# A change to a kernel

A Trainium2 kernel in Tile. Each change is traced through the code before it is run; then its result is given, and at the end why.

## The inputs

From the reference program:

~~~python
D_MODEL = 2048
BATCH = 1
SEQ = 256
DEPTH = 1
GRID_W = 64
CTX_LEN = 256
CONV_WIDTH = D_MODEL // 2
CONV_TAPS = 3
N_DIFF_HEADS = 8
DIFF_HEAD_DIM = 64
ATTN_WIDTH = N_DIFF_HEADS * 2 * DIFF_HEAD_DIM
ROPE_THETA = 10000.0
AXIS_ROT = DIFF_HEAD_DIM // 2
Q_BLOCK = 128
RMS_EPS = 1e-6
QK_SCALE = DIFF_HEAD_DIM ** -0.5
A_OFF = 0
Q_OFF = A_OFF + 4 * CONV_WIDTH
K_OFF = Q_OFF + ATTN_WIDTH
V_OFF = K_OFF + ATTN_WIDTH
ZB_OFF = V_OFF + ATTN_WIDTH
G_OFF = ZB_OFF + ATTN_WIDTH
PROJ_COLS = G_OFF + 2 * D_MODEL
kernel_name = "hybrid_shortconv_diffattn_dit_block"
_drawn_inputs = setup_inputs
def setup_inputs(seed: int = 0) -> dict:
    key = jax.random.key(seed)
    ks = jax.random.split(key, 14)
    f32 = jnp.float32
    x = jax.random.normal(ks[0], (BATCH, SEQ, D_MODEL), f32)
    c = jax.random.normal(ks[1], (BATCH, D_MODEL), f32)
    ctx = jax.random.normal(ks[2], (BATCH, CTX_LEN, D_MODEL), f32)
    c_ctx = jax.random.normal(ks[3], (D_MODEL,), f32)
    w_ada = jax.random.normal(ks[4], (DEPTH, D_MODEL, 3 * D_MODEL), f32) * (0.5 * D_MODEL ** -0.5)
    b_ada = jax.random.normal(ks[5], (DEPTH, 3 * D_MODEL), f32) * 0.01
    w_in = jax.random.normal(ks[6], (DEPTH, D_MODEL, PROJ_COLS), f32) * (D_MODEL ** -0.5)
    conv_w = jax.random.normal(ks[7], (DEPTH, CONV_TAPS, CONV_WIDTH), f32) * (CONV_TAPS ** -0.5)
    diff_lambda = jax.random.normal(ks[8], (DEPTH, 4, DIFF_HEAD_DIM), f32) * 0.1
    subln_w = 1.0 + 0.01 * jax.random.normal(ks[9], (DEPTH, 2 * DIFF_HEAD_DIM), f32)
    w_out_a = jax.random.normal(ks[10], (DEPTH, CONV_WIDTH, D_MODEL), f32) * (CONV_WIDTH ** -0.5)
    w_out_b = jax.random.normal(ks[11], (DEPTH, ATTN_WIDTH, D_MODEL), f32) * (ATTN_WIDTH ** -0.5)
    w_o = jax.random.normal(ks[12], (DEPTH, D_MODEL, D_MODEL), f32) * (D_MODEL ** -0.5)
    final_norm_w = 1.0 + 0.01 * jax.random.normal(ks[13], (D_MODEL,), f32)
    return {"x": x, "c": c, "ctx": ctx, "c_ctx": c_ctx, "w_ada": w_ada, "b_ada": b_ada,
            "w_in": w_in, "conv_w": conv_w, "diff_lambda": diff_lambda, "subln_w": subln_w,
            "w_out_a": w_out_a, "w_out_b": w_out_b, "w_o": w_o, "final_norm_w": final_norm_w}
def setup_inputs(seed=0):
    import zlib
    import numpy as np
    out = dict(_drawn_inputs(seed))
    spreads = {}
    factors = {'b_ada': 7.352, 'diff_lambda': 8.0, 'subln_w': 8.0, 'final_norm_w': 5.563}
    for name, (base, spread) in spreads.items():
        noise = np.random.default_rng([zlib.crc32(name.encode()), seed]).standard_normal(out[name].shape)
        drawn = base * np.exp(spread * noise) if base else spread * noise
        out[name] = __import__('jax').numpy.asarray(drawn.astype(out[name].dtype))
    for name, factor in factors.items():
        out[name] = (out[name] * factor).astype(out[name].dtype)
    return out
~~~

## The kernel

This version passes the check below. Lines that stand in the diff are not repeated here, as marked.

~~~python
import math
from contextlib import ExitStack
import numpy as np
import concourse.bass as bass
import concourse.tile as tile
from concourse import mybir
from concourse._compat import with_exitstack
F32 = mybir.dt.float32
F32R = mybir.dt.float32r
BF16 = mybir.dt.bfloat16
AF = mybir.ActivationFunctionType
ALU = mybir.AluOpType
AX = mybir.AxisListType
P = 128
D = 2048
T = 256
KT = D // P
GROUPS = [(0, 1), (1, 1), (2, 2), (4, 4), (8, 4), (12, 4)]
CONVW = 1024
NH = 8
HD = 64
A_XA, A_GB, A_GC, A_ZA = 0, 1024, 2048, 3072
Q_OFF, K_OFF, V_OFF, ZB_OFF, G_OFF = 4096, 5120, 6144, 7168, 8192
# ... lines 24 to 31 stand in the diff
    row = np.repeat(np.arange(rows, dtype=f), 64)
    col = np.tile(np.arange(64, dtype=f), rows)
    inv = np.power(f(10000.0), -np.arange(0, 32, 2, dtype=f) / f(32)).astype(f)
    ar, ac = row[:, None] * inv, col[:, None] * inv
    ang = np.concatenate([ar, ar, ac, ac], axis=-1).astype(f)
    cos, sin = np.cos(ang).astype(f), np.sin(ang).astype(f)
    sign = np.where((np.arange(64) % 32) < 16, f(-1), f(1))
    k = np.zeros((P, C_ALL), f)
    k[:, C_COS:C_COS + T] = np.concatenate([cos.T, cos.T], 0)
    k[:, C_SIN:C_SIN + T] = np.concatenate([(sin * sign).T, (sin * sign).T], 0)
# ... lines 42 to 78 stand in the diff
        s = sm.tile([P, width], F32, tag="rs_s", name=f"{name}_s")
        A.activation(s, v, AF.Sqrt)
        r = sm.tile([P, width], F32, tag="rs_r", name=f"{name}_r")
        V.reciprocal(r, s)
        t = sm.tile([P, width], F32, tag="rs_t", name=f"{name}_t")
        V.tensor_tensor(t, r, r, op=ALU.mult)
        V.tensor_tensor(t, t, v, op=ALU.mult)
        V.tensor_scalar(t, t, -0.5, 1.5, op0=ALU.mult, op1=ALU.add)
# ... lines 87 to 106 stand in the diff
        return xin
    def prepare_tokens(xin, s, t):
        junk = sm.tile([P, D], BF16, tag="b4", name=f"junk{s}{t}")
        ssq = sm.tile([P, 1], F32, tag="ssq", name=f"ssq{s}{t}")
        A.activation(junk, xin, AF.Square, accum_out=ssq)
# ... lines 112 to 175 stand in the diff
            for i in range(nk):
# ... lines 177 to 420 stand in the diff
    import concourse.bacc as _bacc
    from concourse.bass_utils import run_bass_kernel_spmd as _run
    nc = _bacc.Bacc("TRN2", target_bir_lowering=False, num_devices=1)
    arrays, args = {}, []
    given = {n: np.ascontiguousarray(inputs[n]) for n in _INS} | {"consts": shape_constants()}
    for name, a in given.items():
        arrays[f"in_{name}_dram"] = a
        args.append(nc.dram_tensor(f"in_{name}_dram", a.shape, mybir.dt.from_np(a.dtype), kind="ExternalInput").ap())
    args.append(nc.dram_tensor("out_0_dram", (1, T, D), F32, kind="ExternalOutput").ap())
    with tile.TileContext(nc) as tc:
        block_kernel(tc, *args)
    r = _run(nc, [arrays], core_ids=[0])
    return r.results[0]["out_0_dram"]
~~~

## The check

Each version is built for the chip and then run in the instruction-level simulator with its race detector on. The run must end, and the outputs must be finite and agree with the reference within bounds. A version can fail by a data race, a semaphore race, a deadlock, NaN or inf, wrong values, a read of memory that it has not written, or a refusal by the build. The simulator fills memory that was never written with NaN and refuses most reads of bytes that still belong to an earlier tile. Tile gives a tile its slot at its first write; tiles of one tag take their slots in the order in which the code first writes them, while other ready work may be reordered; a deadlock over slots is found when the kernel is built.

## Change 1, to the kernel above

~~~diff
--- before.py
+++ after.py
@@ -24,8 +24,11 @@
 EPS = 1e-6
 QK_SCALE = HD ** -0.5
 LAM_INIT = 0.8 - 0.6 * math.exp(0.0)
-C_COS, C_SIN, C_SEL, C_SELB, C_ID = 0, 256, 512, 514, 642
+C_ID, C_SEL, C_ONE, C_COS, C_SIN = 0, 128, 130, 258, 514
 C_ALL = 770
+RAWB, T1B = 6, 5
+AHEAD_RAW, AHEAD_SPLIT = 5, 3
+ATT0, ATTS = 1, 3
 def shape_constants():
     f = np.float32
     rows = T // 64
@@ -42,37 +45,113 @@
     p = np.arange(P)
     for s in range(2):
         k[:, C_SEL + s] = (p % 32 == s)
-    k[:, C_SELB:C_SELB + P] = (p % 32 == 0)[:, None]
+    k[:, C_ONE:C_ONE + P] = 1.0
     k[:, C_ID:C_ID + P] = np.eye(P, dtype=f)
     return k
 @with_exitstack
 def block_kernel(ctx: ExitStack, tc: tile.TileContext, x, c, cx, c_ctx, w_ada, b_ada, w_in, conv_w,
                  diff_lambda, subln_w, w_out_a, w_out_b, w_o, final_w, consts, out):
     nc = tc.nc
-    V, A = nc.vector, nc.scalar
+    V, A, G, E = nc.vector, nc.scalar, nc.gpsimd, nc.tensor
     one = ctx.enter_context(tc.tile_pool(name="one", bufs=1))
-    wp = ctx.enter_context(tc.tile_pool(name="wp", bufs=2))
+    wp = ctx.enter_context(tc.tile_pool(name="wp", bufs=4))
     sm = ctx.enter_context(tc.tile_pool(name="sm", bufs=2))
-    ps = ctx.enter_context(tc.tile_pool(name="ps", bufs=4, space=bass.MemoryType.PSUM))
-    pm = ctx.enter_context(tc.tile_pool(name="pm", bufs=2, space=bass.MemoryType.PSUM))
-    def bank(name="mm"):
-        return ps.tile([P, 512], F32, tag="mm", name=name)
-    def misc(name="misc"):
-        return pm.tile([P, 512], F32, tag="misc", name=name)
+    ps = ctx.enter_context(tc.tile_pool(name="ps", bufs=8, space=bass.MemoryType.PSUM))
+    def bank(name):
+        return ps.tile([P, 512], F32, tag="bank", name=name)
+    specs, made = {}, {}
+    def later(name, shape, tag, dtype=F32):
+        specs[name] = (shape, dtype, tag)
+        def get():
+            if name not in made:
+                made[name] = one.tile(shape, dtype, tag=tag, name=name)
+            return made[name]
+        return get
+    plan = []
+    def do(fn, *args):
+        plan.append((None, lambda _, fn=fn, args=args: fn(*args)))
+    def use(spec, fn):
+        plan.append((spec, fn))
+    def split(raw, hi, lo):
+        A.copy(hi, raw)
+        V.tensor_tensor(lo, raw, hi.bitcast(F32), op=ALU.subtract)
+    def piece(w, k0, nk, c0, name, dst=None):
+        return (w, k0, nk, c0, 512, name, True, dst)
+    def rawpiece(w, k0, nk, c0, width, name):
+        return (w, k0, nk, c0, width, name, False, None)
+    def run_plan(ahead_raw, ahead_split):
+        loads = [s for s, _ in plan if s is not None]
+        raws, parts = {}, {}
+        state = {"raw": 0, "split": 0}
+        def advance(done):
+            while True:
+                if state["split"] < min(len(loads), done + ahead_split) and state["split"] < state["raw"]:
+                    n = state["split"]
+                    w, k0, nk, c0, width, name, two, dst = loads[n]
+                    raw = raws.pop(n)
+                    if two:
+                        hi, lo = dst() if dst else (wp.tile([P, nk, 512], F32R, tag="hi", name=f"hi_{name}"),
+                                         wp.tile([P, nk, 512], F32R, tag="lo", name=f"lo_{name}"))
+                        split(raw, hi, lo)
+                        parts[n] = (hi, lo)
+                    else:
+                        parts[n] = raw
+                    state["split"] += 1
+                elif state["raw"] < min(len(loads), state["split"] + ahead_raw):
+                    n = state["raw"]
+                    w, k0, nk, c0, width, name, two, dst = loads[n]
+                    raw = wp.tile([P, nk, width], F32, tag="raw", name=f"raw_{name}", bufs=RAWB)
+                    nc.sync.dma_start(raw, w[k0 * P:(k0 + nk) * P, c0:c0 + width].rearrange("(k p) n -> p k n", p=P))
+                    raws[n] = raw
+                    state["raw"] += 1
+                else:
+                    return
+        n = 0
+        for spec, fn in plan:
+            if spec is None:
+                fn(None)
+            else:
+                advance(n)
+                fn(parts.pop(n))
+                n += 1
+        plan.clear()
     cst = one.tile([P, C_ALL], F32, name="cst")
     nc.sync.dma_start(cst, consts)
     cosT, sinT = cst[:, C_COS:C_COS + T], cst[:, C_SIN:C_SIN + T]
-    sel, selb = cst[:, C_SEL:C_SEL + 2], cst[:, C_SELB:C_SELB + P]
-    ident = cst[:, C_ID:C_ID + P]
+    sel, ident = cst[:, C_SEL:C_SEL + 2], cst[:, C_ID:C_ID + P]
+    H = one.tile([P, 2, KT, 2, T], F32R, name="H")
     NV = 105
-    vec = one.tile([P, P], F32, tag="h1", name="vec")
-    nc.sync.dma_start(vec[0:16, :], c.rearrange("b (k p) -> (b k) p", p=P))
-    nc.sync.dma_start(vec[16:32, :], c_ctx.rearrange("(k p) -> k p", p=P))
-    nc.sync.dma_start(vec[32:80, :], b_ada.rearrange("b (k p) -> (b k) p", p=P))
-    nc.sync.dma_start(vec[80:104, :], conv_w.rearrange("b t (k p) -> (b t k) p", p=P))
-    nc.sync.dma_start(vec[104:105, :], subln_w)
-    dl = one.tile([P, 4, HD], F32, tag="h0", name="dl")
-    nc.sync.dma_start(dl, diff_lambda.rearrange("b f d -> b (f d)").broadcast_to([P, 4 * HD]).rearrange("p (f d) -> p f d", d=HD))
+    vec = one.tile([P, P], F32, tag="vv0", name="vec")
+    nc.scalar.dma_start(vec[0:16, :], c.rearrange("b (k p) -> (b k) p", p=P))
+    nc.scalar.dma_start(vec[16:32, :], c_ctx.rearrange("(k p) -> k p", p=P))
+    nc.scalar.dma_start(vec[32:80, :], b_ada.rearrange("b (k p) -> (b k) p", p=P))
+    nc.scalar.dma_start(vec[80:104, :], conv_w.rearrange("b t (k p) -> (b t k) p", p=P))
+    nc.scalar.dma_start(vec[104:105, :], subln_w)
+    dl = one.tile([P, 4, HD], F32, tag="vv1", name="dl")
+    nc.scalar.dma_start(dl, diff_lambda.rearrange("b f d -> b (f d)").broadcast_to([P, 4 * HD])
+                        .rearrange("p (f d) -> p f d", d=HD))
+    vt_ps = bank("vt_ps")
+    E.transpose(vt_ps[:, :NV], vec[0:NV, :], ident[0:NV, 0:NV])
+    vt = one.tile([P, NV], F32, name="vt")
+    V.tensor_copy(vt, vt_ps[:, :NV])
+    bT, convT = vt[:, 32:80], vt[:, 80:104]
+    subT = one.tile([P, 1], F32, name="subT")
+    V.tensor_scalar(subT, vt[:, 104:105], 1.0 - LAM_INIT, None, op0=ALU.mult)
+    cT = one.tile([P, KT, 32], F32, name="cT")
+    G.memset(cT, 0.0)
+    csg = one.tile([P, 32], F32, name="csg")
+    A.activation(csg, vt[:, 0:32], AF.Sigmoid)
+    V.tensor_tensor(cT[:, :, 0:2].rearrange("p k s -> p s k"), vt[:, 0:32].rearrange("p (s k) -> p s k", s=2),
+                    csg.rearrange("p (s k) -> p s k", s=2), op=ALU.mult)
+    lam2 = one.tile([P, 2], F32, name="lam2")
+    lpr = sm.tile([P, 2, HD], F32, tag="b2", name="lpr")
+    V.tensor_tensor(lpr, dl.rearrange("p (a b) d -> p a b d", b=2)[:, :, 0, :],
+                    dl.rearrange("p (a b) d -> p a b d", b=2)[:, :, 1, :], op=ALU.mult)
+    V.tensor_reduce(lam2, lpr, AX.X, ALU.add)
+    A.activation(lam2, lam2, AF.Exp)
+    nlam = one.tile([P, 1], F32, name="nlam")
+    V.tensor_tensor(nlam, lam2[:, 1:2], lam2[:, 0:1], op=ALU.subtract)
+    V.tensor_scalar(nlam, nlam, -LAM_INIT, None, op0=ALU.add)
     def rstd_of(ssq, n, width, name):
         v = sm.tile([P, width], F32, tag="rs_v", name=f"{name}_v")
         V.tensor_scalar(v, ssq, 1.0 / n, EPS, op0=ALU.mult, op1=ALU.add)
@@ -87,20 +166,9 @@
         r2 = sm.tile([P, width], F32, tag="rs_r2", name=f"{name}_r2")
         V.tensor_tensor(r2, r, t, op=ALU.mult)
         return r2
-    lam2 = one.tile([P, 2], F32, name="lam2")
-    lpr = sm.tile([P, 2, HD], F32, tag="b2", name="lpr")
-    V.tensor_tensor(lpr, dl.rearrange("p (a b) d -> p a b d", b=2)[:, :, 0, :],
-                    dl.rearrange("p (a b) d -> p a b d", b=2)[:, :, 1, :], op=ALU.mult)
-    V.tensor_reduce(lam2, lpr, AX.X, ALU.add)
-    A.activation(lam2, lam2, AF.Exp)
-    nlam = one.tile([P, 1], F32, name="nlam")
-    V.tensor_tensor(nlam, lam2[:, 1:2], lam2[:, 0:1], op=ALU.subtract)
-    V.tensor_scalar(nlam, nlam, -LAM_INIT, None, op0=ALU.add)
-    XT0 = one.tile([P, KT, T], F32, tag="xt0", name="XT0")
-    XT1 = [one.tile([P, KT // 2, T], F32, tag=f"xt1{n}", name=f"XT1{n}") for n in "ab"]
-    H = [one.tile([P, KT, 2, T], F32R, tag=f"h{s}", name=f"H{s}") for s in range(2)]
+    XT = [one.tile([P, KT // 2, T], F32, tag=f"xt{n}", name=f"XT{n}") for n in range(4)]
     def xt(s, k, n):
-        return XT0[:, k:k + n, :] if s == 0 else XT1[k // 8][:, k % 8:k % 8 + n, :]
+        return XT[2 * s + k // 8][:, k % 8:k % 8 + n, :]
     def load_tokens(s, t):
         xin = one.tile([P, D], F32, tag=("kT", "vv")[s] + str(t), name=f"xin{s}{t}")
         nc.sync.dma_start(xin, (x, cx)[s][0, t * P:(t + 1) * P, :])
@@ -112,64 +180,41 @@
         r = rstd_of(ssq, D, 1, f"r{s}{t}")
         V.tensor_scalar(xin, xin, r, None, op0=ALU.mult)
         for g in range(KT // 4):
-            pt = misc(f"xt_{s}{t}{g}")
+            pt = bank(f"xt_{s}{t}{g}")
             for i in range(4):
                 k = g * 4 + i
-                nc.tensor.transpose(pt[:, i * P:(i + 1) * P], xin[:, k * P:(k + 1) * P], ident)
+                E.transpose(pt[:, i * P:(i + 1) * P], xin[:, k * P:(k + 1) * P], ident)
             A.copy(xt(s, g * 4, 4)[:, :, t * P:(t + 1) * P], pt.rearrange("p (k q) -> p k q", q=P))
-    for s in range(2):
-        for t in range(2):
-            prepare_tokens(load_tokens(s, t), s, t)
-    vt_ps = misc("vt_ps")
-    nc.tensor.transpose(vt_ps[:, :NV], vec[0:NV, :], ident[0:NV, 0:NV])
-    vt = one.tile([P, NV], F32, name="vt")
-    V.tensor_copy(vt, vt_ps[:, :NV])
-    bT = vt[:, 32:80]
-    convT = vt[:, 80:104]
-    subT = one.tile([P, 1], F32, name="subT")
-    V.tensor_scalar(subT, vt[:, 104:105], 1.0 - LAM_INIT, None, op0=ALU.mult)
-    cT = one.tile([P, KT, 32], F32, name="cT")
-    V.memset(cT, 0.0)
-    csg = one.tile([P, 32], F32, name="csg")
-    A.activation(csg, vt[:, 0:32], AF.Sigmoid)
-    V.tensor_tensor(cT[:, :, 0:2].rearrange("p k s -> p s k"), vt[:, 0:32].rearrange("p (s k) -> p s k", s=2),
-                    csg.rearrange("p (s k) -> p s k", s=2), op=ALU.mult)
-    def load_raw(w, r0, nk, c0, width, name):
-        raw = wp.tile([P, nk, width], F32, tag="raw", name=f"raw_{name}", bufs=3)
-        nc.sync.dma_start(raw, w[r0:r0 + nk * P, c0:c0 + width].rearrange("(k p) n -> p k n", p=P))
-        return raw
-    def split(raw, hi, lo):
-        A.copy(hi, raw)
-        V.tensor_tensor(lo, raw, hi.bitcast(F32), op=ALU.subtract)
-    def load_split(w, k0, nk, c0, name):
-        raw = load_raw(w, k0 * P, nk, c0, 512, name)
-        hi = wp.tile([P, nk, 512], F32R, tag="hi", name=f"hi_{name}")
-        lo = wp.tile([P, nk, 512], F32R, tag="lo", name=f"lo_{name}")
-        split(raw, hi, lo)
-        return hi, lo
     scT = one.tile([P, KT, 2], F32, name="scT")
     shT = one.tile([P, KT, 2], F32, name="shT")
-    def ada_rows(c0, width, name):
-        pa = misc(f"ada_{name}")
-        n = 2048 // width
-        for k in range(KT):
-            if k % n == 0:
-                raw = load_raw(w_ada[0], k * P, n, c0, width, f"ada_{name}{k}")
-            i = k % 4
-            nc.tensor.matmul(pa[32 * i:32 * i + 32, 0:width], cT[:, k, :], raw[:, k % n, :],
-                             start=k < 4, stop=k >= KT - 4)
-        row = sm.tile([P, width], F32, tag="b2", name=f"arow_{name}")
-        V.tensor_copy(row, pa[:, 0:width])
-        return row
-    def ada_cols(k0, nk, part):
-        row = ada_rows(part * D + k0 * P, nk * P, f"{part}_{k0}")
-        pt = misc(f"adat_{part}_{k0}")
-        for i in range(nk):
-            nc.tensor.matmul(pt[:, 2 * i:2 * i + 2], row[:, i * P:(i + 1) * P], sel, start=True, stop=True)
-        dst = (shT, scT)[part][:, k0:k0 + nk, :]
-        b = bT[:, part * KT + k0:part * KT + k0 + nk].unsqueeze(2).broadcast_to([P, nk, 2])
-        V.scalar_tensor_tensor(dst, pt[:, 0:2 * nk].rearrange("p (k s) -> p k s", s=2), float(part), b,
-                               op0=ALU.add, op1=ALU.add)
+    def ada_items(k0, nk, part):
+        width = nk * P
+        per = min(KT, 1024 // width)
+        box = {}
+        items = []
+        def fn(kk):
+            def f(raw):
+                if kk == 0:
+                    box["pa"] = bank(f"ada_{part}_{k0}")
+                pa = box["pa"]
+                for i in range(per):
+                    k = kk + i
+                    q = 32 * (k % 4)
+                    E.matmul(pa[q:q + 32, 0:width], cT[:, k, :], raw[:, i, :], start=k < 4, stop=k >= KT - 4)
+                if kk + per == KT:
+                    row = sm.tile([P, width], F32, tag="b2", name=f"arow_{part}_{k0}")
+                    V.tensor_copy(row, pa[:, 0:width])
+                    pt = bank(f"adat_{part}_{k0}")
+                    for i in range(nk):
+                        E.matmul(pt[:, 2 * i:2 * i + 2], row[:, i * P:(i + 1) * P], sel, start=True, stop=True)
+                    dst = (shT, scT)[part][:, k0:k0 + nk, :]
+                    b = bT[:, part * KT + k0:part * KT + k0 + nk].unsqueeze(2).broadcast_to([P, nk, 2])
+                    V.scalar_tensor_tensor(dst, pt[:, 0:2 * nk].rearrange("p (k s) -> p k s", s=2), float(part), b,
+                                           op0=ALU.add, op1=ALU.add)
+            return f
+        for kk in range(0, KT, per):
+            items.append((rawpiece(w_ada[0], kk, per, part * D + k0 * P, width, f"ada{part}_{k0}_{kk}"), fn(kk)))
+        return items
     def modulate(k0, nk):
         for s in range(2):
             hf = sm.tile([P, nk, T], F32, tag="b4", name=f"hf{k0}{s}")
@@ -177,244 +222,358 @@
                 k = k0 + i
                 V.tensor_scalar(hf[:, i, :], xt(s, k, 1)[:, 0, :], scT[:, k, s:s + 1], shT[:, k, s:s + 1],
                                 op0=ALU.mult, op1=ALU.add)
-            split(hf, H[s][:, k0:k0 + nk, 0, :], H[s][:, k0:k0 + nk, 1, :])
-    def cols_by_tokens(ps_out, hi, lo, i, cs, m, first, last):
-        full = m.rearrange("p a t -> p (a t)")
+            split(hf, H[:, s, k0:k0 + nk, 0, :], H[:, s, k0:k0 + nk, 1, :])
+    kT = [later(f"kT{j}", [P, 4, 2, T], f"kT{j}") for j in range(2)]
+    vv = [later(f"vv{j}", [P, 4, 512], f"vv{j}") for j in range(2)]
+    def add_into(dst, pb, first):
         if first:
-            nc.tensor.matmul(ps_out, hi[:, i, cs], full, start=True, stop=False)
-        nc.tensor.matmul(ps_out[:, T:2 * T], lo[:, i, cs], m[:, 0, :], start=False, stop=first and last)
-        if not first:
-            nc.tensor.matmul(ps_out, hi[:, i, cs], full, start=False, stop=last)
+            A.copy(dst, pb)
+        else:
+            V.tensor_tensor(dst, pb, dst, op=ALU.add)
+    def kv_items(k0, nk, j, is_v):
+        box = {}
+        per = min(nk, 2)
+        off = (V_OFF if is_v else K_OFF) + j * 512
+        def fn(kk):
+            def f(parts):
+                hi, lo = parts
+                for b in range(4):
+                    if kk == k0:
+                        box[b] = bank(f"{'kv'[is_v]}{k0}_{j}{b}")
+                    pb = box[b]
+                    for i in range(per):
+                        k = kk + i
+                        first, last = k == k0, k == k0 + nk - 1
+                        if is_v:
+                            ts = slice((b % 2) * P, (b % 2) * P + P)
+                            hh, hl = H[:, b // 2, k, 0, ts], H[:, b // 2, k, 1, ts]
+                            ops = ((hh, hi[:, i, :]), (hh, lo[:, i, :]), (hl, hi[:, i, :]))
+                        else:
+                            cs = slice(b * P, (b + 1) * P)
+                            mh, ml = H[:, :, k, 0, :], H[:, :, k, 1, :]
+                            ops = ((hi[:, i, cs], mh), (hi[:, i, cs], ml), (lo[:, i, cs], mh))
+                        for n, (l, r) in enumerate(ops):
+                            E.matmul(pb, l, r, start=first and n == 0, stop=last and n == 2)
+                    if kk + per == k0 + nk:
+                        add_into(vv[j]()[:, b, :] if is_v else kT[j]()[:, b].rearrange("p s t -> p (s t)"), pb, k0 == 0)
+            return f
+        return [(piece(w_in[0], kk, per, off, f"{'kv'[is_v]}{j}_{kk}"), fn(kk)) for kk in range(k0, k0 + nk, per)]
     def joined(pb, name, dst=None):
-        half = sm.tile([P, T], F32, tag="t1", bufs=5, name=f"half_{name}")
+        half = sm.tile([P, T], F32, tag="t1", bufs=T1B, name=f"half_{name}")
         A.copy(half, pb[:, T:2 * T])
-        full = sm.tile([P, T], F32, tag="t1", bufs=5, name=f"full_{name}") if dst is None else dst
+        full = sm.tile([P, T], F32, tag="t1", bufs=T1B, name=f"full_{name}") if dst is None else dst
         V.tensor_tensor(full, pb[:, 0:T], half, op=ALU.add)
         return full
-    def project(w, c0, nk, mov, evac, name):
-        pbs = [bank(f"{name}_{ct}") for ct in range(4)]
-        for kq in range(nk // 4):
-            hi, lo = load_split(w, kq * 4, 4, c0, f"{name}{kq}")
-            for ct in range(4):
-                for i in range(4):
-                    k = kq * 4 + i
-                    cols_by_tokens(pbs[ct], hi, lo, i, slice(ct * P, (ct + 1) * P), mov(k), k == 0, k == nk - 1)
-                if kq == nk // 4 - 1:
-                    evac(ct, pbs[ct])
+    def project_items(w, c0, nk, mov, evac, name):
+        box = {}
+        def fn(kk):
+            def f(parts):
+                hi, lo = parts
+                for ct in range(4):
+                    cs = slice(ct * P, (ct + 1) * P)
+                    if kk == 0:
+                        box[ct] = bank(f"{name}_{ct}")
+                    pb = box[ct]
+                    for i in range(2):
+                        k = kk + i
+                        m = mov(k)
+                        full = m.rearrange("p a t -> p (a t)")
+                        if k == 0:
+                            E.matmul(pb, hi[:, i, cs], full, start=True, stop=False)
+                        E.matmul(pb[:, T:2 * T], lo[:, i, cs], m[:, 0, :], start=False, stop=False)
+                        if k > 0:
+                            E.matmul(pb, hi[:, i, cs], full, start=False, stop=k == nk - 1)
+                    if kk + 2 == nk:
+                        evac(ct, pb)
+            return f
+        return [(piece(w, kk, 2, c0, f"{name}_{kk}"), fn(kk)) for kk in range(0, nk, 2)]
     def h_lat(k):
-        return H[0][:, k]
-    kT = [one.tile([P, 4, 2, T], F32, tag=f"kT{j}", name=f"kT{j}") for j in range(2)]
-    vv = [one.tile([P, 4, 512], F32, tag=f"vv{j}", name=f"vv{j}") for j in range(2)]
-    def keys(k0, nk, j):
-        hi, lo = load_split(w_in[0], k0, nk, K_OFF + j * 512, f"k{k0}{j}")
-        for ct in range(4):
-            for s in range(2):
-                pb = bank(f"k{k0}{j}{ct}{s}")
-                for i in range(nk):
-                    cols_by_tokens(pb, hi, lo, i, slice(ct * P, (ct + 1) * P), H[s][:, k0 + i], i == 0, i == nk - 1)
-                dst = kT[j][:, ct, 1 - s, :]
-                if k0 == 0:
-                    A.copy(dst, pb[:, T:2 * T])
-                else:
-                    V.tensor_tensor(dst, pb[:, T:2 * T], dst, op=ALU.add)
-                V.tensor_tensor(dst, pb[:, 0:T], dst, op=ALU.add)
-    def values(k0, nk, j):
-        hi, lo = load_split(w_in[0], k0, nk, V_OFF + j * 512, f"v{k0}{j}")
-        for tt in range(4):
-            s, t = 1 - tt // 2, tt % 2
-            pb = bank(f"v{k0}{j}{tt}")
-            for i in range(nk):
-                hh = H[s][:, k0 + i, 0, t * P:(t + 1) * P]
-                hl = H[s][:, k0 + i, 1, t * P:(t + 1) * P]
-                nc.tensor.matmul(pb, hl, hi[:, i, :], start=i == 0, stop=False)
-                nc.tensor.matmul(pb, hh, lo[:, i, :], start=False, stop=False)
-                nc.tensor.matmul(pb, hh, hi[:, i, :], start=False, stop=i == nk - 1)
-            dst = vv[j][:, tt, :]
-            if k0 == 0:
-                A.copy(dst, pb)
-            else:
-                V.tensor_tensor(dst, pb, dst, op=ALU.add)
+        return H[:, 0, k]
     def rope(dst, t, name):
-        sh = sm.tile([P, T], F32, tag="t1", bufs=5, name=f"rope_{name}")
+        sh = sm.tile([P, T], F32, tag="t1", bufs=T1B, name=f"rope_{name}")
         V.stream_shuffle(sh, t, [i ^ 16 for i in range(32)])
         V.tensor_tensor(sh, sh, sinT, op=ALU.mult)
         V.tensor_tensor(dst, t, cosT, op=ALU.mult)
         V.tensor_tensor(dst, dst, sh, op=ALU.add)
-    ada_cols(*GROUPS[0], 1)
-    ada_cols(*GROUPS[0], 0)
-    modulate(*GROUPS[0])
+    xins = {}
+    def token_load(s, t):
+        xins[s, t] = load_tokens(s, t)
+    for s in range(2):
+        for t in range(2):
+            token_load(s, t)
+    first_sc, first_sh = ada_items(*GROUPS[0], 1), ada_items(*GROUPS[0], 0)
+    for it in first_sc + first_sh:
+        use(*it)
+    for s in range(2):
+        for t in range(2):
+            do(prepare_tokens, xins[s, t], s, t)
+    do(modulate, *GROUPS[0])
     for n, g in enumerate(GROUPS):
-        more = n + 1 < len(GROUPS)
-        keys(*g, 0)
-        if more:
-            ada_cols(*GROUPS[n + 1], 1)
-        keys(*g, 1)
-        if more:
-            ada_cols(*GROUPS[n + 1], 0)
-            modulate(*GROUPS[n + 1])
-        values(*g, 0)
-        values(*g, 1)
-    for h in range(NH):
-        kl = kT[h // 4][:, h % 4, 1, :]
+        nxt = []
+        if n + 1 < len(GROUPS):
+            nxt = ada_items(*GROUPS[n + 1], 1) + ada_items(*GROUPS[n + 1], 0)
+        kk = kv_items(*g, 0, False) + kv_items(*g, 1, False)
+        per = -(-len(nxt) // len(kk))
+        for i, it in enumerate(kk):
+            use(*it)
+            for a in nxt[i * per:(i + 1) * per]:
+                use(*a)
+        if nxt:
+            do(modulate, *GROUPS[n + 1])
+        for it in kv_items(*g, 0, True) + kv_items(*g, 1, True):
+            use(*it)
+    def rope_k(h):
+        kl = kT[h // 4]()[:, h % 4, 0, :]
         rope(kl, kl, f"k{h}")
-    qT = one.tile([P, NH, T], F32, tag="xt1a", name="qT")
+    qT = later("qT", [P, NH, T], "xt0")
     def q_evac(j):
         def f(ct, pb):
             h = j * 4 + ct
-            rope(qT[:, h, :], joined(pb, f"q{h}"), f"q{h}")
+            rope(qT()[:, h, :], joined(pb, f"q{h}"), f"q{h}")
         return f
     for j in range(2):
-        project(w_in[0], Q_OFF + j * 512, KT, h_lat, q_evac(j), f"q{j}")
-    osb = one.tile([P, 2, NH, P], F32, tag="xt1b", name="osb")
-    def attention(h, t):
+        for n, it in enumerate(project_items(w_in[0], Q_OFF + j * 512, KT, h_lat, q_evac(j), f"q{j}")):
+            use(*it)
+            if n >= 2 and n % 2 == 0 or n == 7:
+                do(rope_k, j * 4 + min(n // 2 - 1, 3) + (n == 7))
+    def osb(t):
+        return qT().rearrange("p h (t e) -> p t h e", e=P)[:, t]
+    att = {}
+    def scores(h, t):
         n = f"{h}{t}"
-        sc = pm.tile([P, 2, 512], F32, tag="sc", name=f"sc{n}", bufs=1)
-        for m in range(2):
-            rows = slice(m * HD, (m + 1) * HD)
-            nc.tensor.matmul(sc[:, m, :], qT[rows, h, t * P:(t + 1) * P],
-                             kT[h // 4][rows, h % 4, :, :].rearrange("p s t -> p (s t)"), start=True, stop=True)
-        mx = sm.tile([P, 2], F32, tag="mx", name=f"mx{n}")
-        V.tensor_reduce(mx, sc, AX.X, ALU.max)
-        V.tensor_scalar(mx, mx, -QK_SCALE, None, op0=ALU.mult)
         e = sm.tile([P, 2, 512], F32, tag="b4", name=f"e{n}")
         sums = sm.tile([P, 2], F32, tag="sums", name=f"sums{n}")
+        mx = sm.tile([P, 2], F32, tag="mx", name=f"mx{n}")
         for m in range(2):
-            A.activation(e[:, m, :], sc[:, m, :], AF.Exp, bias=mx[:, m:m + 1], scale=QK_SCALE,
-                         accum_out=sums[:, m:m + 1])
+            sc = bank(f"sc{n}{m}")
+            rows = slice(m * HD, (m + 1) * HD)
+            E.matmul(sc, qT()[rows, h, t * P:(t + 1) * P], kT[h // 4]()[rows, h % 4, :, :].rearrange("p s t -> p (s t)"),
+                     start=True, stop=True)
+            V.tensor_reduce(mx[:, m:m + 1], sc, AX.X, ALU.max)
+            V.tensor_scalar(mx[:, m:m + 1], mx[:, m:m + 1], -QK_SCALE, None, op0=ALU.mult)
+            A.activation(e[:, m, :], sc, AF.Exp, bias=mx[:, m:m + 1], scale=QK_SCALE, accum_out=sums[:, m:m + 1])
         r = sm.tile([P, 2], F32, tag="rr", name=f"rr{n}")
         V.reciprocal(r, sums)
         V.tensor_scalar(r[:, 1:2], r[:, 1:2], nlam, None, op0=ALU.mult)
         V.tensor_scalar(e[:, 1, :], e[:, 1, :], r[:, 1:2], None, op0=ALU.mult)
         V.scalar_tensor_tensor(e[:, 0, :], e[:, 0, :], r[:, 0:1], e[:, 1, :], op0=ALU.mult, op1=ALU.add)
-        tp = misc(f"aT{n}")
+        att[h, t] = e
+    def probs_t(h, t):
+        n = f"{h}{t}"
+        e = att[h, t]
+        tp = bank(f"aT{n}")
         for kb in range(4):
-            nc.tensor.transpose(tp[:, kb * P:(kb + 1) * P], e[:, 0, kb * P:(kb + 1) * P], ident)
+            E.transpose(tp[:, kb * P:(kb + 1) * P], e[:, 0, kb * P:(kb + 1) * P], ident)
         aT = sm.tile([P, 4, P], F32, tag="b2", name=f"aT{n}")
         A.copy(aT, tp.rearrange("p (k q) -> p k q", q=P))
-        po = misc(f"o{n}")
+        att[h, t] = aT
+    def mix(h, t):
+        aT = att.pop((h, t))
+        po = bank(f"o{h}{t}")
         for kb in range(4):
-            nc.tensor.matmul(po[:, 0:P], aT[:, kb, :], vv[h // 4][:, kb, (h % 4) * P:(h % 4 + 1) * P], start=kb == 0, stop=kb == 3)
-        V.tensor_copy(osb[:, t, h, :], po[:, 0:P])
-    U = one.tile([P, 8, 2, T], F32R, tag="xt0", name="U")
-    mid = one.tile([P, 16, T], F32, tag="h1", name="mid")
-    ya_all, zs = mid[:, 0:8, :], mid[:, 8:16, :]
-    def conv_branch(j, between):
-        ya = ya_all[:, j * 4:j * 4 + 4, :]
+            E.matmul(po[:, 0:P], aT[:, kb, :], vv[h // 4]()[:, kb, (h % 4) * P:(h % 4 + 1) * P], start=kb == 0, stop=kb == 3)
+        V.tensor_copy(osb(t)[:, h, :], po[:, 0:P])
+    U = [later(f"U{j}", [P, 4, 2, T], f"xt{2 + j}", F32R) for j in range(2)]
+    ya_all = later("ya", [P, 8, T], "xt1")
+    def conv_items(j):
+        def ya(ct):
+            return ya_all()[:, j * 4 + ct, :]
         def xa(ct, pb):
-            joined(pb, f"xa{j}{ct}", ya[:, ct, :])
+            joined(pb, f"xa{j}{ct}", ya(ct))
         def gc(ct, pb):
             t = joined(pb, f"gc{j}{ct}")
-            u = sm.tile([P, T + 2], F32, tag="t1", bufs=5, name=f"u{j}{ct}")
+            u = sm.tile([P, T + 2], F32, tag="t1", bufs=T1B, name=f"u{j}{ct}")
             V.memset(u[:, 0:T + 2:T + 1], 0.0)
-            V.tensor_tensor(u[:, 1:T + 1], t, ya[:, ct, :], op=ALU.mult)
+            V.tensor_tensor(u[:, 1:T + 1], t, ya(ct), op=ALU.mult)
             w = [convT[:, tap * 8 + j * 4 + ct:tap * 8 + j * 4 + ct + 1] for tap in range(3)]
-            y = ya[:, ct, :]
+            y = ya(ct)
             V.tensor_scalar(y, u[:, 0:T], w[0], None, op0=ALU.mult)
             V.scalar_tensor_tensor(y, u[:, 1:T + 1], w[1], y, op0=ALU.mult, op1=ALU.add)
             V.scalar_tensor_tensor(y, u[:, 2:T + 2], w[2], y, op0=ALU.mult, op1=ALU.add)
         def gb(ct, pb):
             t = joined(pb, f"gb{j}{ct}")
-            V.tensor_tensor(ya[:, ct, :], t, ya[:, ct, :], op=ALU.mult)
+            V.tensor_tensor(ya(ct), t, ya(ct), op=ALU.mult)
         def za(ct, pb):
             t = joined(pb, f"za{j}{ct}")
-            sg = sm.tile([P, T], F32, tag="t1", bufs=5, name=f"zas{j}{ct}")
+            sg = sm.tile([P, T], F32, tag="t1", bufs=T1B, name=f"zas{j}{ct}")
             A.activation(sg, t, AF.Sigmoid)
             V.tensor_tensor(t, t, sg, op=ALU.mult)
-            V.tensor_tensor(ya[:, ct, :], t, ya[:, ct, :], op=ALU.mult)
-            split(ya[:, ct, :], U[:, j * 4 + ct, 0, :], U[:, j * 4 + ct, 1, :])
+            V.tensor_tensor(ya(ct), t, ya(ct), op=ALU.mult)
+            split(ya(ct), U[j]()[:, ct, 0, :], U[j]()[:, ct, 1, :])
+        items = []
         for off, f, nm in ((A_XA, xa, "xa"), (A_GC, gc, "gc"), (A_GB, gb, "gb"), (A_ZA, za, "za")):
-            project(w_in[0], off + j * 512, KT, h_lat, f, f"{nm}{j}")
-            between()
-    todo = [(h, t) for h in range(NH) for t in range(2)]
-    def some_attention():
-        for _ in range(2):
-            if todo:
-                attention(*todo.pop(0))
-    conv_branch(0, some_attention)
-    conv_branch(1, some_attention)
+            items += project_items(w_in[0], off + j * 512, KT, h_lat, f, f"{nm}{j}")
+        return items
+    units = [(h, t) for h in range(NH) for t in range(2)]
+    stages = {}
+    for n, u in enumerate(units):
+        for lag, f in ((0, scores), (2, probs_t), (3, mix)):
+            stages.setdefault(ATT0 + ATTS * n + lag, []).insert(0, (f, u))
+    for n, it in enumerate(conv_items(0) + conv_items(1)):
+        use(*it)
+        for f, u in stages.pop(n, []):
+            do(f, *u)
+    for n in sorted(stages):
+        for f, u in stages[n]:
+            do(f, *u)
+    zs = later("zs", [P, NH, T], "vv1")
     def zb_evac(j):
         def f(ct, pb):
             h = j * 4 + ct
             t = joined(pb, f"zb{h}")
-            sg = sm.tile([P, T], F32, tag="t1", bufs=5, name=f"zbs{h}")
+            sg = sm.tile([P, T], F32, tag="t1", bufs=T1B, name=f"zbs{h}")
             A.activation(sg, t, AF.Sigmoid)
-            V.scalar_tensor_tensor(zs[:, h, :], t, subT, sg, op0=ALU.mult, op1=ALU.mult)
+            V.scalar_tensor_tensor(zs()[:, h, :], t, subT, sg, op0=ALU.mult, op1=ALU.mult)
         return f
-    for j in range(2):
-        project(w_in[0], ZB_OFF + j * 512, KT, h_lat, zb_evac(j), f"zb{j}")
-    OB = [one.tile([P, 4, 2, T], F32R, tag=f"kT{j}", name=f"OB{j}") for j in range(2)]
-    for t in range(2):
+    OB = [later(f"OB{j}", [P, 4, 2, T], f"kT{j}", F32R) for j in range(2)]
+    def head_norm(t):
         sq = sm.tile([P, NH, P], F32, tag="b4", name=f"osq{t}")
-        V.tensor_tensor(sq, osb[:, t], osb[:, t], op=ALU.mult)
+        V.tensor_tensor(sq, osb(t), osb(t), op=ALU.mult)
         ssq = sm.tile([P, NH], F32, tag="ossq", name=f"ossq{t}")
         V.tensor_reduce(ssq, sq, AX.X, ALU.add)
         r = rstd_of(ssq, P, NH, f"ro{t}")
-        V.tensor_tensor(osb[:, t], osb[:, t], r.unsqueeze(2).broadcast_to([P, NH, P]), op=ALU.mult)
-    for h in range(NH):
-        tp = misc(f"oT{h}")
+        V.tensor_tensor(osb(t), osb(t), r.unsqueeze(2).broadcast_to([P, NH, P]), op=ALU.mult)
+    def head_out(h):
+        tp = bank(f"oT{h}")
         for t in range(2):
-            nc.tensor.transpose(tp[:, t * P:(t + 1) * P], osb[:, t, h, :], ident)
-        g = sm.tile([P, T], F32, tag="t1", bufs=5, name=f"og{h}")
-        V.tensor_tensor(g, tp[:, 0:T], zs[:, h, :], op=ALU.mult)
-        split(g, OB[h // 4][:, h % 4, 0, :], OB[h // 4][:, h % 4, 1, :])
-    M = one.tile([P, KT, 2, T], F32R, tag="h1", name="M")
-    gm = one.tile([P, 8, T], F32, tag="xt1b", name="gm")
-    gt, ms = gm[:, 0:4, :], gm[:, 4:8, :]
-    def merge(j):
+            E.transpose(tp[:, t * P:(t + 1) * P], osb(t)[:, h, :], ident)
+        g = sm.tile([P, T], F32, tag="t1", bufs=T1B, name=f"og{h}")
+        V.tensor_tensor(g, tp[:, 0:T], zs()[:, h, :], op=ALU.mult)
+        split(g, OB[h // 4]()[:, h % 4, 0, :], OB[h // 4]()[:, h % 4, 1, :])
+    for j in range(2):
+        for n, it in enumerate(project_items(w_in[0], ZB_OFF + j * 512, KT, h_lat, zb_evac(j), f"zb{j}")):
+            use(*it)
+            if j == 0 and n in (2, 4):
+                do(head_norm, n // 2 - 1)
+            if j == 1 and n in (1, 3, 5, 7):
+                do(head_out, n // 2)
+    M = H[:, 1]
+    gm = later("gm", [P, 8, T], "xt1")
+    def merge_items(j):
         def gate(ct, pb):
-            A.activation(gt[:, ct, :], joined(pb, f"g{j}{ct}"), AF.Sigmoid)
+            A.activation(gm()[:, ct, :], joined(pb, f"g{j}{ct}"), AF.Sigmoid)
         def first(ct, pb):
-            V.tensor_tensor(ms[:, ct, :], joined(pb, f"y{j}{ct}"), gt[:, ct, :], op=ALU.mult)
+            V.tensor_tensor(gm()[:, 4 + ct, :], joined(pb, f"y{j}{ct}"), gm()[:, ct, :], op=ALU.mult)
         def second(ct, pb):
             t = joined(pb, f"z{j}{ct}")
-            V.tensor_tensor(t, t, gt[:, ct, :], op=ALU.mult)
-            V.tensor_tensor(t, t, ms[:, ct, :], op=ALU.add)
+            V.tensor_tensor(t, t, gm()[:, ct, :], op=ALU.mult)
+            V.tensor_tensor(t, t, gm()[:, 4 + ct, :], op=ALU.add)
             split(t, M[:, j * 4 + ct, 0, :], M[:, j * 4 + ct, 1, :])
-        project(w_in[0], G_OFF + j * 512, KT, h_lat, gate, f"ga{j}")
-        project(w_out_a[0], j * 512, 8, lambda k: U[:, k], first, f"ya{j}")
-        project(w_in[0], G_OFF + D + j * 512, KT, h_lat, gate, f"gb{j}")
-        project(w_out_b[0], j * 512, 8, lambda k: OB[k // 4][:, k % 4], second, f"yb{j}")
-    gate_bc = one.tile([P, D], F32, tag="vv0", name="gate_bc")
-    fw = one.tile([P, D], F32, tag="vv1", name="fw")
-    def gate_rows(j):
-        row = ada_rows(2 * D + j * 512, 512, f"g{j}")
-        pg = misc(f"gbc{j}")
-        nc.tensor.matmul(pg, selb, row, start=True, stop=True)
-        gsl = gate_bc[:, j * 512:(j + 1) * 512]
-        V.tensor_tensor(gsl, pg, gsl, op=ALU.add)
-    nc.sync.dma_start(gate_bc, b_ada[:, 2 * D:3 * D].broadcast_to([P, D]))
-    nc.sync.dma_start(fw, final_w.unsqueeze(0).broadcast_to([P, D]))
+        return (project_items(w_in[0], G_OFF + j * 512, KT, h_lat, gate, f"ga{j}")
+                + project_items(w_out_a[0], j * 512, 8, lambda k: U[k // 4]()[:, k % 4], first, f"ya{j}")
+                + project_items(w_in[0], G_OFF + D + j * 512, KT, h_lat, gate, f"gb{j}")
+                + project_items(w_out_b[0], j * 512, 8, lambda k: OB[k // 4]()[:, k % 4], second, f"yb{j}"))
+    gate_bc = later("gate_bc", [P, D], "vv0")
+    fw = later("fw", [P, D], "xt0")
+    def load_rows():
+        nc.sync.dma_start(gate_bc(), b_ada[:, 2 * D:3 * D].broadcast_to([P, D]))
+        nc.sync.dma_start(fw(), final_w.unsqueeze(0).broadcast_to([P, D]))
+    do(load_rows)
+    ones = cst[:, C_ONE:C_ONE + P]
+    def gate_items(j):
+        box = {}
+        def fn(kk):
+            def f(raw):
+                if kk == 0:
+                    box["acc"] = sm.tile([P, 512], F32, tag="b2", name=f"gacc{j}")
+                acc = box["acc"]
+                for i in range(2):
+                    cs = cT[:, kk + i, 0:1]
+                    if kk + i == 0:
+                        V.tensor_scalar(acc, raw[:, i, :], cs, None, op0=ALU.mult)
+                    else:
+                        V.scalar_tensor_tensor(acc, raw[:, i, :], cs, acc, op0=ALU.mult, op1=ALU.add)
+                if kk + 2 == KT:
+                    pg = bank(f"gbc{j}")
+                    E.matmul(pg, ones, acc, start=True, stop=True)
+                    gsl = gate_bc()[:, j * 512:(j + 1) * 512]
+                    V.tensor_tensor(gsl, pg, gsl, op=ALU.add)
+            return f
+        return [(rawpiece(w_ada[0], kk, 2, 2 * D + j * 512, 512, f"gate{j}_{kk}"), fn(kk)) for kk in range(0, KT, 2)]
     for j in range(4):
-        merge(j)
-        gate_rows(j)
-    yo = [one.tile([P, D], F32, tag=("xt1a", "h0")[t], name=f"yo{t}") for t in range(2)]
-    ssq = [one.tile([P, 4], F32, name=f"fssq{t}") for t in range(2)]
+        gi = gate_items(j)
+        for n, it in enumerate(merge_items(j)):
+            use(*it)
+            if j == 0 and n in (1, 3, 5, 7):
+                do(head_out, 4 + n // 2)
+            if n % 3 == 2:
+                use(*gi.pop(0))
+        assert not gi
+    yo = [later(f"yo{t}", [P, D], ("xt1", "vv1")[t]) for t in range(2)]
+    fss = [one.tile([P, 4], F32, name=f"fssq{t}") for t in range(2)]
+    def load_residual(t):
+        nc.sync.dma_start(yo[t](), x[0, t * P:(t + 1) * P, :])
     for t in range(2):
-        nc.sync.dma_start(yo[t], x[0, t * P:(t + 1) * P, :])
-    for j in range(4):
+        do(load_residual, t)
+    def out_mm(pb, t, k, hi, lo, i):
+        ts = slice(t * P, (t + 1) * P)
+        hh, hl = M[:, k, 0, ts], M[:, k, 1, ts]
+        for n, (l, r) in enumerate(((hh, hi), (hh, lo), (hl, hi))):
+            E.matmul(pb, l, r[:, i, :], start=k == 0 and n == 0, stop=k == KT - 1 and n == 2)
+    def out_evac(pb, j, t):
         cs = slice(j * 512, (j + 1) * 512)
-        pbs = [bank(f"f{j}{t}") for t in range(2)]
-        for kq in range(4):
-            hi, lo = load_split(w_o[0], kq * 4, 4, j * 512, f"o{j}{kq}")
-            for t in range(2):
-                ts = slice(t * P, (t + 1) * P)
-                for i in range(4):
-                    k = kq * 4 + i
-                    nc.tensor.matmul(pbs[t], M[:, k, 1, ts], hi[:, i, :], start=k == 0, stop=False)
-                    nc.tensor.matmul(pbs[t], M[:, k, 0, ts], lo[:, i, :], start=False, stop=False)
-                    nc.tensor.matmul(pbs[t], M[:, k, 0, ts], hi[:, i, :], start=False, stop=k == KT - 1)
-        for t in range(2):
-            g = sm.tile([P, 512], F32, tag="b2", name=f"fg{j}{t}")
-            V.tensor_tensor(g, pbs[t], gate_bc[:, cs], op=ALU.mult)
-            V.tensor_tensor(yo[t][:, cs], yo[t][:, cs], g, op=ALU.add)
-            A.activation(g, yo[t][:, cs], AF.Square, accum_out=ssq[t][:, j:j + 1])
-            V.tensor_tensor(yo[t][:, cs], yo[t][:, cs], fw[:, cs], op=ALU.mult)
-    for t in range(2):
+        g = sm.tile([P, 512], F32, tag="b2", name=f"fg{j}{t}")
+        V.tensor_tensor(g, pb, gate_bc()[:, cs], op=ALU.mult)
+        V.tensor_tensor(yo[t]()[:, cs], yo[t]()[:, cs], g, op=ALU.add)
+        A.activation(g, yo[t]()[:, cs], AF.Square, accum_out=fss[t][:, j:j + 1])
+        V.tensor_tensor(yo[t]()[:, cs], yo[t]()[:, cs], fw()[:, cs], op=ALU.mult)
+    def out_items(j):
+        box = {}
+        def fn(kk):
+            def f(parts):
+                hi, lo = parts
+                for t in range(2):
+                    if kk == 0:
+                        box[t] = bank(f"f{j}{t}")
+                    for i in range(2):
+                        out_mm(box[t], t, kk + i, hi, lo, i)
+                    if kk + 2 == KT:
+                        out_evac(box[t], j, t)
+            return f
+        return [(piece(w_o[0], kk, 2, j * 512, f"o{j}_{kk}"), fn(kk)) for kk in range(0, KT, 2)]
+    def finish(t):
         tot = sm.tile([P, 1], F32, tag="ssq", name=f"ftot{t}")
-        V.tensor_reduce(tot, ssq[t], AX.X, ALU.add)
+        V.tensor_reduce(tot, fss[t], AX.X, ALU.add)
         r = rstd_of(tot, D, 1, f"rf{t}")
-        V.tensor_scalar(yo[t], yo[t], r, None, op0=ALU.mult)
-        nc.sync.dma_start(out[0, t * P:(t + 1) * P, :], yo[t])
+        for q in range(4):
+            cs = slice(q * 512, (q + 1) * 512)
+            if q % 2:
+                A.mul(yo[t]()[:, cs], yo[t]()[:, cs], r)
+            else:
+                V.tensor_scalar(yo[t]()[:, cs], yo[t]()[:, cs], r, None, op0=ALU.mult)
+            nc.sync.dma_start(out[0, t * P:(t + 1) * P, cs], yo[t]()[:, cs])
+    def last_items(j):
+        hi_all = H[:, 0].rearrange("p k a t -> p k (a t)")
+        held = []
+        pb = [None, None]
+        def fn(kk):
+            def f(parts):
+                held.append((kk, parts))
+                if kk == 0:
+                    pb[0] = bank(f"f{j}0")
+                for i in range(2):
+                    out_mm(pb[0], 0, kk + i, *parts, i)
+                if kk + 2 == KT:
+                    out_evac(pb[0], j, 0)
+                    pb[1] = bank(f"f{j}1")
+                    for k2, p2 in held:
+                        for i in range(2):
+                            out_mm(pb[1], 1, k2 + i, *p2, i)
+                    finish(0)
+                    out_evac(pb[1], j, 1)
+                    finish(1)
+            return f
+        return [(piece(w_o[0], kk, 2, j * 512, f"o{j}_{kk}",
+                       lambda kk=kk: (hi_all[:, kk:kk + 2, :],
+                                      (U + OB)[kk // 4]().rearrange("p k a t -> p k (a t)")[:, kk % 4:kk % 4 + 2, :])),
+                 fn(kk))
+                for kk in range(0, KT, 2)]
+    for j in range(3):
+        for it in out_items(j):
+            use(*it)
+    for it in last_items(3):
+        use(*it)
+    run_plan(AHEAD_RAW, AHEAD_SPLIT)
 _INS = ['x', 'c', 'ctx', 'c_ctx', 'w_ada', 'b_ada', 'w_in', 'conv_w', 'diff_lambda', 'subln_w',
         'w_out_a', 'w_out_b', 'w_o', 'final_norm_w']
 def kernel(**inputs):
~~~

### Trace

**1. Hunks in diff order.**
- Constants: the columns of `cst` are relaid, `C_ONE` replaces `C_SELB`, and `RAWB`, `T1B`, the look-ahead depths and the attention offsets are added.
- Setup: `wp` goes to bufs 4, and one PSUM tag `bank` has 8 slots. New are `later`, the plan, `run_plan`, a single tile `H` and the early `vt`/`cT`/`nlam` block.
- Tokens: four `XT` tiles use tags xt0..xt3, and `ada_items` replaces `ada_rows`.
- `kv_items` reads both streams, with latent first in `kT` and `vv`.
- q, attention, conv, zb and merge become plan items. The attention output is stored inside `qT`.
- The gate is computed on Vector and summed by `ones`. `last_items` puts its splits into `H[:, 0]`, `U` and `OB`.

**2. Constants.** The columns are ident 0..127, sel 128..129, ones 130..257, cos 258..513 and sin 514..769. They end exactly at `C_ALL = 770`, with no overlap.

**3. SBUF bytes per partition.**
- `one`: cst 3080, H 2·16·2·256·4 = 65536, kT/vv 4·8192 = 32768, xt 4·8192 = 32768, and small tiles 2900. The sum is 137052.
- `wp`: raw 6·4096, hi 4·4096 and lo 4·4096, together 57344.
- `sm`: b4 8192, b2 4096, t1 5·1056 = 5280, and small tags about 640, together 18208.
- The total is 212604, plus about 164 of padding to 32 bytes, which gives 212768. The limit is about 212800.
- The removed layout had h0+h1 = 65536, xt0+xt1a+xt1b = 32768, raw 3·8192 and hi/lo 2·8192 each. Those equal the new sums, so there is no growth.

**4. PSUM.** Eight slots of 2 KiB are all 8 banks. A kv pass holds 4, with ada's `pa` and `pt` making 6. A projection holds 4, and attention adds two `sc` tiles or one `tp`/`po` at a time, so the live set stays within 8. Each bank is read out in its last item.

**5. Look-ahead.** At `advance(0)`, splits 0..2 and raws 0..7 are emitted, while raw has 6 slots. Can raw 6 wait for ever?
- Items 0..3 are ada pieces, read directly by matmuls. Raw 6 needs one slot back, for instance from raw 0.
- The matmuls of item 0 need only raw 0, `cT` and a bank, and none of these comes after raw 6. They are ready work and may pass the waiting DMA.
- In the middle, split pieces give back raw after `split`. That needs hi/lo slots, of which at most 3 of 4 are held (`done + ahead_split`).
- At the end, `last_items` uses `dst`, so its held pieces take no hi/lo slot. No cycle forms.

**6. Single-slot tags, in order of first write.**
- vv0: vec, xin10, vv0, gate_bc. `vec` is read by the early transpose. `xin10` is read in `prepare_tokens`, before any kv item.
- vv1: dl, xin11, vv1, zs, yo1. The last mix is at stage 1+45+3 = 49 of 64 conv items, before zb.
- kT0/kT1: xin, kT, OB. The scores end at stage 46, before `head_out`.
- xt1: XT1, ya, gm, yo0. xt2/xt3: XT, U. All are in plan order.
- xt0: XT0, qT, fw. Here `do(load_rows)` precedes `head_out` 4..7, which still read `osb(t)`, a view of `qT`.

**7. Does the fw load overwrite or deadlock?** The slot goes to `fw` only after every reader of `qT`, so nothing is overwritten. The last readers are the transposes of `head_out(7)`. They need a bank and normalised `qT`, and the tail needs `zs` and t1. None needs `fw`, whose first reader is `out_evac`. Weight DMAs behind it are ready work and may go ahead. The order is awkward but has no cycle.

**8. Ada.** Widths 128, 256 and 512 give per = 8, 4 and 2, so 2, 4 and 8 items. `q = 32 * (k % 4)` starts each quadrant once with `start=k < 4`. The Trainium skill's PSUM page has the clear act per bank and written quadrant, so the four starts do not clear each other. `sel` sums rows 32q+s. All 128 rows of `pa` are written before `V.tensor_copy`.

**9. Keys and values.** For `b`, the key output columns are (s t) with s = 0 latent. Values use `b // 2` as the stream, so block b matches key block kb. `rope_k` turns index 0, the latent half. The order differs from the old [ctx, lat], but softmax with matching values does not depend on it. First start is `first and n == 0`, last stop is n == 2. The moving operand `H[:, :, k, 0, :]` is [P, 2, 256] against a [P, 512] output: 512 elements on each side, partitions from dim 0. Whether the builder demands equal ranks is not shown.

**10. Rope schedule.** n = 2, 4, 6, 7 gives heads 0, 1, 2, 3 for each j. All heads are rotated before stage 1.

**11. Attention inside qT.** `osb(t)[:, h, :]` is `qT[:, h, t*128:(t+1)*128]`. Only `scores(h, t)` reads that slice as q, three stages before `mix(h, t)` overwrites it. Stage 4 runs scores of unit 1 and then mix of unit 0, on different slices. `e` is freed by `probs_t` before the next score, and b4 has two slots.

**12. Conv, zb, merge.** The projection arithmetic is the old one with two k per piece. `head_norm` runs at n = 2 and 4, `head_out` 0..3 at n = 1, 3, 5, 7 of zb1 after zb0 wrote those `zs`, and 4..7 in merge 0 after zb1. `merge_items` has 8+4+8+4 = 24 items, so n % 3 == 2 pops exactly 8 gate pieces. M is `H[:, 1]`, whose context contents were last read by kv.

**13. Gate.** `acc` takes w·c over 16 k with the scalar `cT[:, k, 0:1]`, then `ones` sums partitions into every row. That is the latent gate. `acc` stays in b2 across a merge, where no other b2 tile is written. The bias comes by the `gate_bc` DMA before the add.

**14. Last items.** Splits are at most 3 items ahead, so they begin within `out_items(2)`, after every read of `h_lat`, `U` and `OB`. Pieces kk = 0, 2, .., 14 map to `H[:, 0]` rows kk..kk+1 and tile kk//4, offset 0 or 2, each [P, 2, 512]. M lies in the other half of H. `finish(0)` follows all four `fss[0]` columns, as `finish(1)` does for its own.

**15. New operands.** `A.mul` with `r` a [P,1] tile: ScalarE accepts a per-partition pointer scale, though the printed lines do not show that this helper does. `G.memset` targets SBUF, which is legal.

**16. Weighing.** No certain fault was found. The riskiest new access is the `fw` write into `qT`'s slot, closed by the slot being given only after the `head_out` transposes, which do not depend on `fw`. What remains is builder strictness over the 3-D moving operand and `A.mul`, and slot waits in the look-ahead. The forecast is a pass.

Verdict before the run: it passes the check (chance of passing: 77 in 100).

### Result

The version passed the check.

## Why change 1 passed

A near version read memory that it had not written, or went out of bounds:

~~~text
RuntimeError: Attempt to read data for sbuf tensor OB1_5667 (id: 890) accessed memory that's potentially conflicting with
  - kT1_410 (line 67, id: 82)
~~~

From that version to this one:

~~~diff
--- before.py
+++ after.py
@@ -495,4 +495,6 @@
         for n, it in enumerate(merge_items(j)):
             use(*it)
+            if j == 0 and n in (1, 3, 5, 7):
+                do(head_out, 4 + n // 2)
             if n % 3 == 2:
                 use(*gi.pop(0))
~~~

The change splits `head_out` over two places. Heads 0 to 3 run during the second `zb` projection. Heads 4 to 7 depend on `do(head_out, 4 + n // 2)` inside the first merge.

With n = 1, 3, 5, 7 that call gives 4, 5, 6, 7, and those calls fill all four rows of `OB[1]`. The read comes later. `merge_items(0)` has 8 + 4 + 8 + 4 = 24 items. The `yb` items are n = 20 to 23, and `OB[k // 4]` reaches tile 1 at n = 22. All four writes are in the plan by n = 7.

The near version lacks exactly the two added lines. `later` then creates `OB1` at its first use, a read, with no `split` into it before that. It shares tag `kT1` with the old keys. Its message names a read of `OB1` against `kT1`, which fits those missing writes. The deciding rule, from the message and the stated check, is that most reads of bytes still belonging to an earlier tile are refused, this read of `OB1` among them. Write before read comes from plan order.

The early `do(load_rows)` is harmless in this run: `fw` takes `qT`'s slot only once the transposes that read `osb(t)` are done.

On a chip. No chip run of this version is shown, and a pass in the simulator leaves that open.

The trace in hindsight. The forecast was right. Step 12 touches the deciding place, "4..7 in merge 0 after zb1". It checks `zs` only and never compares those writes with the first `OB[1]` read at n = 22; step 16 ranks the `fw` load first instead.

Step 4 is false in "two `sc` tiles or one `tp`/`po` at a time": stage 4 issues `scores` of unit 1 and `mix` of unit 0, so up to 2 + 1 banks beside the projection's 4, 7 of 8.

The byte total 212768 recounts correctly. Steps 5 and 7 assumed scheduler freedom, and steps 9 and 15 left operand shape and `A.mul` open. The pass settles these for build and simulator only.

To carry over. When per-head work is split across interleaved plan items, list every index each part writes and confirm that the write of each index precedes the first read of that index in the shared-tag tile, here heads 4 to 7 before their reads in `OB[1]`.
